# A change to a kernel

A Trainium2 kernel in raw Bass. Each change is traced through the code before it is run; then its result is given, and at the end why.

## The inputs

From the reference program:

~~~python
D_MODEL = 1024
BATCH = 1
SEQ = 256
DEPTH = 2
DEC_BATCH = 1
DEC_SEQ = 64
PAST_LEN = 256
CHUNK = 64
EPS = 1e-6
F32 = jnp.float32
D_RNN = 512
RNN_BLOCKS = 8
RNN_BLOCK = D_RNN // RNN_BLOCKS
CONV_W = 4
LRU_C = 8.0
D_POOL = 512
POOL_WINDOWS = (2, 4, 8, 16)
POOL_GROUPS = 4
POOL_GROUP = D_POOL // POOL_GROUPS
POOL_HIST = 15
N_HEADS = 8
HEAD_DIM = 64
ROT_DIM = HEAD_DIM // 4
ROPE_THETA = 500000.0
D_ATT = N_HEADS * 2 * HEAD_DIM
Q_BLOCK = 128
N_BRANCH = 3
IN_COLS = 2 * D_RNN + D_POOL + 3 * D_ATT + N_BRANCH * D_MODEL
PEER_HEADS = 8
D_KEY = 256
N_KEYS = 128
N_EXPERTS = N_KEYS * N_KEYS
PEER_TOPK = 16
PEER_BLOCK = 256
kernel_name = 'hybrid_rglru_pool_diffattn_peer_stream_step'
~~~

The reference program's inputs, by name, type and shape:

~~~text
x_prompt: float32 [1, 256, 1024]
x_sample: float32 [1, 64, 1024]
cache_k: float32 [2, 1, 256, 8, 2, 64]
cache_v: float32 [2, 1, 256, 8, 128]
state_conv: float32 [2, 1, 3, 512]
state_lru: float32 [2, 1, 512]
state_pool: float32 [2, 1, 15, 512]
norm1_g: float32 [2, 1024]
w_in: float32 [2, 1024, 7680]
conv_w: float32 [2, 4, 512]
conv_b: float32 [2, 512]
lru_wa: float32 [2, 8, 64, 64]
lru_ba: float32 [2, 512]
lru_wx: float32 [2, 8, 64, 64]
lru_bx: float32 [2, 512]
lru_L: float32 [2, 512]
pool_w: float32 [2, 4, 128, 128]
pool_scale: float32 [2, 512]
lam_q1: float32 [2, 64]
lam_k1: float32 [2, 64]
lam_q2: float32 [2, 64]
lam_k2: float32 [2, 64]
subln_g: float32 [2, 128]
proj_a: float32 [2, 512, 1024]
proj_b: float32 [2, 512, 1024]
proj_c: float32 [2, 1024, 1024]
w_out: float32 [2, 1024, 1024]
norm2_g: float32 [2, 1024]
peer_wq: float32 [2, 1024, 2048]
peer_subkeys: float32 [2, 2, 128, 128]
peer_u: float32 [2, 16384, 1024]
peer_v: float32 [2, 16384, 1024]
final_g: float32 [1024]
~~~

## The kernel

This version passes the check below. Parts that the changes do not touch are left out, as marked.

~~~python
from contextlib import ExitStack
import numpy as np
import concourse.bass as bass
from concourse import mybir
F32 = mybir.dt.float32
U32 = mybir.dt.uint32
ALU = mybir.AluOpType
ACT = mybir.ActivationFunctionType
AX_X = mybir.AxisListType.X
P = 128
DEPTH, D_MODEL, SEQ, DEC_SEQ, PAST = 2, 1024, 256, 64, 256
TOK = SEQ + DEC_SEQ
TILES = 3
TOKD = TILES * P
KC = D_MODEL // P
D_RNN = D_POOL = 512
RC = D_RNN // P
CONV_W, POOL_HIST, CHUNK = 4, 15, 64
HEADS, HD = 8, 64
# ... lines 20 to 24 left out
PH, NK, TOPK = 8, 128, 16
# ... lines 26 to 37 left out
ROW = dict(conv_state=0, pool_state=3, lru_state=18, conv_w=19, conv_b=23, lru_ba=24, lru_bx=25,
           lru_L=26, pool_scale=27)
NROW = 28
ST_CP, ST_PP, ST_CS, ST_PS, ST_LP, ST_LS = 0, 3, 18, 21, 36, 37
UNIT = 256
SLOTS = 5
# ... lines 44 to 50 stand in the diff
    + [x for h in range(PH - 2) for x in ((2, h), (1, h + 2))] + [(2, PH - 2), (2, PH - 1)]
UNITS = len(ORDER)
STEPS = [(n, g) for n, (t, _) in enumerate(ORDER) for g in range(PICKS_T[t] // GROUP)]
GROUPS = len(STEPS)
# ... lines 55 to 90 stand in the diff
    with ctx:
        def sb(name, shape, dt=F32):
            return ctx.enter_context(nc.sbuf_tensor(name, shape, dt))
        started = []
        def signal(name, per_layer, unit=1, start=0):
            s = Signal(ctx.enter_context(nc.semaphore(name)), per_layer, unit, start)
            if start:
                started.append(s)
            return s
        def landing(name, per_layer):
            return signal(name, per_layer, 16)
        def parts(name, size):
# ... lines 103 to 115 left out
            return cut
        X = sb("X", [P, TILES, D_MODEL])
# ... lines 118 to 130 stand in the diff
        SALL0 = cut(2 * PH, NK, at=0)
        HN0 = cut(D_MODEL)
# ... lines 133 to 135 left out
        CAND2 = cut(TOPK, TOPK)
        UVX = cut(ROW_UV)
# ... lines 138 to 145 stand in the diff
        RG = cut(RC, XC_W)
        IG = cut(RC, XC_W)
# ... lines 148 to 159 left out
        MT0 = cut(KC, P)
# ... lines 161 to 167 left out
        rows = cut(D_RNN, at=10672)
# ... lines 169 to 199 left out
        DG = GC[:, D_MODEL:D_MODEL + N_DG * CHUNK].rearrange("p (n c) -> p n c", n=N_DG)
# ... lines 201 to 216 left out
        IDX = sb("IDX", [P, 2, TOPK], U32)
# ... lines 218 to 225 left out
        ps = ctx.enter_context(nc.psum_tensor("ps", [P, 8 * 512], F32))
        def bank(i, a=0, b=512):
            return ps[:, i * 512 + a:i * 512 + b]
        setup = signal("setup", 0)
# ... lines 230 to 236 stand in the diff
        qkv_used = [signal(f"qkv_used{i}", HEADS // 2, start=1) for i in range(2)]
        cache_in = [landing(f"cache_in{i}", 2 * HEADS // 2) for i in range(2)]
        layer_done = signal("layer_done", 4, start=1)
# ... lines 240 to 249 left out
        nt_ev = signal("nt_ev", 2 * TILES * TURNS)
# ... lines 251 to 292 left out
        ga_ps = signal("ga_ps", GB * N_BRANCH)
# ... lines 294 to 304 stand in the diff
        mb_ev = signal("mb_ev", CHUNKS)
        mt_ready = signal("mt_ready", 1)
        xb_ps = signal("xb_ps", GB)
        xb_ev = signal("xb_ev", GB)
        x_done = signal("x_done", 2)
        wq012_in = [landing(f"wq012_in{i}", 1) for i in range(AHEAD)]
        wqh_in = landing("wqh_in", 2 * (PH - AHEAD))
        wqh_used = signal("wqh_used", 2 * (PH - AHEAD))
        pq_ps = signal("pq_ps", Q_BLOCKS)
        pq_ev = signal("pq_ev", Q_BLOCKS)
        sc_ps = signal("sc_ps", Q_BLOCKS)
        sc_ev = signal("sc_ev", Q_BLOCKS)
# ... lines 317 to 324 stand in the diff
        dg_ready = signal("dg_ready", PICKS)
        shifted = signal("shifted", 2)
# ... lines 327 to 334 stand in the diff
            def row(name, n=1):
                return rows[ROW[name]:ROW[name] + n, :]
            def diag(t, half):
                a = half * HD
                return t[a:a + HD, :, a:a + HD]
            def blocks(w, half):
                return w[l].rearrange("(c two) i j -> two i c j", two=2)[half]
# ... lines 342 to 365 left out
        small_in = landing("small_in", NSMALL)
        block = ctx.enter_context(nc.Block())
        @block.sync
        def _(sp):
            for t in range(2):
# ... lines 371 to 376 stand in the diff
                at = 0
                for k, src in enumerate(srcs):
                    c = src.shape[0] // P
                    i = sp.dma_start(W[:, slot, at:at + c, :], src.rearrange("(c p) n -> p c n", p=P))
                    at += c
                    i.then_inc(w_in_slot[slot].sem, 16)
            with sp.Fori(0, DEPTH) as l:
                def ff_unit(u):
# ... lines 385 to 399 stand in the diff
                with sp.Fori(0, HEADS // 2) as g:
                    for par in range(2):
                        h = g * 2 + par
                        sp.wait_ge(*qkv_used[par].at(l, g))
                        for part in range(3):
                            col = COL_Q + part * HEADS * HW + h * HW
                            sp.dma_start(
                                WQKV[par][:, :, part * HW:(part + 1) * HW],
                                w_in[l, :, bass.ds(col, HW)].rearrange("(c p) n -> p c n", p=P))\
# ... lines 409 to 411 left out
                            .then_inc(cache_in[par].sem, 16)
# ... lines 413 to 419 stand in the diff
                    sp.dma_start(two(W[:, slot].rearrange("p c n -> p (c n)")), src.rearrange("k p m -> p k m"))\
                        .then_inc(w_in_slot[slot].sem, 16)
                def half(i, src):
                    return sp.dma_start(WH[i].rearrange("p c n -> p (c n)"), src)
                for u in range(GB):
                    for b in range(5):
                        blocks(b, FF_USES[b] + u, merge_w[l, b, 2 * u:2 * u + 2])
                sp.wait_ge(*yt_ps.at(l, HEADS))
# ... lines 428 to 449 stand in the diff
                    half(5, query_w[l, 2 * AHEAD + n]).then_inc(wqh_in.sem, 16)
                def rest_out(u):
                    if u < 2:
                        for i in range(2 * u, 2 * u + 2):
# ... lines 454 to 476 stand in the diff
            sp.dma_start(y_sample[0], HN[2][0:DEC_SEQ, :]).then_inc(stored.sem, 16)
            sp.wait_ge(stored.sem, 3 * 16)
        @block.gpsimd
        def _(pool):
# ... lines 481 to 484 left out
            pool.memset(rows[:, :], 0.0).then_inc(setup.sem, 1)
# ... lines 486 to 501 left out
            pool.dma_start(PINV[:, :, :], pool_inv.partition_broadcast(P)).then_inc(loaded_t.sem, 16)
# ... lines 503 to 527 left out
            table = peer_uv.rearrange("l e d -> (l e) d")
            def gathers(l, n):
                t, first = ORDER[n][0], GROUP * STEPS.index((n, 0))
# ... lines 531 to 543 stand in the diff
                        rotary(l, g, par)
# ... lines 545 to 553 left out
                pool.drain().then_inc(layer_done.sem, 1)
                pool.wait_ge(*layer_done.at(l, 4))
        @block.tensor
        def _(pe):
            pe.wait_ge(setup.sem, 13)
            def norm_turn(l, n, tiles):
                for t in tiles:
                    pe.wait_ge(*hn_ready.at(l, n * TILES + t + 1))
                    for a in range(TURNS):
                        done = (n * TILES + t) * TURNS + a
                        if done >= 2:
                            pe.wait_ge(*nt_ev.at(l, done - 1))
                        for c in range(KC // TURNS):
                            i = pe.transpose(bank(TURN_BANK[n][t] + a, c * P, (c + 1) * P),
                                             HN[t][:, (a * KC // TURNS + c) * P:(a * KC // TURNS + c + 1) * P],
                                             ident[:, :])
                        i.then_inc(nt_ps.sem, 1)
            def qkv(l, h, par, tiles):
                for t in tiles:
# ... lines 573 to 584 left out
                    if t == TILES - 1:
                        pe.drain().then_inc(qkv_used[par].sem, 1)
            def gate(l, u, b):
                pe.wait_ge(*sga_ev.at(l, u * N_BRANCH + (b + 1 - N_BRANCH)))
                pe.wait_ge(*w_in_slot[b].at(l, FF_USES[b] + u + 1))
# ... lines 590 to 593 left out
                pe.drain().then_inc(w_used[b].sem, 1)
            def branches(l, u):
                pe.wait_ge(*m0_ev.at(l, u))
                pe.wait_ge(*w_in_slot[3].at(l, FF_USES[3] + u + 1))
# ... lines 598 to 601 left out
                pe.drain().then_inc(w_used[3].sem, 1)
                pe.wait_ge(*w_in_slot[4].at(l, FF_USES[4] + u + 1))
# ... lines 604 to 607 left out
                pe.drain().then_inc(w_used[4].sem, 1)
            def merged_turn(l, u):
# ... lines 610 to 614 left out
                                     ident[:, :])
# ... lines 616 to 651 stand in the diff
                    pe.wait_ge(*xb_ev.at(l, 1))
                pe.wait_ge(*w_in_slot[u % 2].at(l, BEFORE_REST[u % 2] + u // 2 + 1))
                for t in range(2):
                    for c in range(KC):
                        i = pe.matmul(two(bank(4 + u % 3, t * UNIT, (t + 1) * UNIT)), MT[:, c, t * P:(t + 1) * P],
                                      W2[u % 2][:, :, c, :], start=c == 0, stop=c == KC - 1)
                i.then_inc(xb_ps.sem, 1)
                pe.drain().then_inc(w_used[u % 2].sem, 1)
            def first_queries(l, h, k):
                if k == 0 and h >= 1:
                    pe.wait_ge(*sc_ev.at(l, h))
                if h >= AHEAD:
                    pe.wait_ge(*wqh_in.at(l, 2 * (h - AHEAD) + k + 1))
# ... lines 665 to 670 left out
                if k == 1:
                    i.then_inc(pq_ps.sem, 1)
                if h >= AHEAD:
                    pe.drain().then_inc(wqh_used.sem, 1)
# ... lines 675 to 679 left out
            def rest_queries(l, h):
                slot = h % 2
                pe.wait_ge(*sc_ev.at(l, PH + h - 1))
                pe.wait_ge(*w_in_slot[slot].at(l, BEFORE_Q[slot] + h // 2 + 1))
# ... lines 684 to 687 left out
                i.then_inc(pq_ps.sem, 1)
                pe.drain().then_inc(w_used[slot].sem, 1)
            def rest_scores(l, h):
                pe.wait_ge(*pq_ev.at(l, PH + h + 1))
# ... lines 692 to 696 left out
            def head(l, g, par, nxt):
# ... lines 698 to 751 left out
                pe.drain().then_inc(cache_free.sem, 1)
            def experts(l, s):
                t = ORDER[STEPS[s][0]][0]
                acc = ACC[t]
# ... lines 756 to 762 stand in the diff
                                for half in range(2):
                                    r = slice(half * CHUNK, (half + 1) * CHUNK)
                                    o = ((half + swap) % 2) * CHUNK
                                    n = (acc + 2 * half + d) * 512
# ... lines 767 to 774 stand in the diff
                    for k in range(2):
# ... lines 776 to 782 left out
                    pe.drain().then_inc(w_used[FF_SLOT[u]].sem, 1)
# ... lines 784 to 836 left out
                for u in range(GB):
                    branches(l, u)
                    if u + 1 < GB:
                        for b in range(N_BRANCH):
                            gate(l, u + 1, b)
# ... lines 842 to 858 stand in the diff
                    first_queries(l, 0, k)
# ... lines 860 to 866 stand in the diff
                    first_queries(l, 2, k)
                chunk(l, 2)
                first_scores(l, 2)
                for s in range(GROUPS):
# ... lines 871 to 877 left out
                    if h < PH:
                        if s % 4 < 2:
                            first_queries(l, h, s % 4)
                        if s % 4 == 2:
# ... lines 882 to 888 stand in the diff
                        if at == 0:
                            if h == 0:
                                pe.wait_ge(*nt_ev.at(l, 2 * TILES * TURNS))
# ... lines 892 to 897 stand in the diff
        def _(act):
            act.wait_ge(setup.sem, 13)
            act.wait_ge(loaded_x.sem, 4 * 16)
            def squares(tiles):
                for t in tiles:
                    act.activation(HN[t], X[:, t, :], ACT.Square, accum_out=ss[:, t:t + 1])
                    act.drain()
                    act.activation(sd[:, t:t + 1], ss[:, t:t + 1], ACT.Sqrt, bias=eps_c[:, :], scale=1.0 / D_MODEL)\
                        .then_inc(sq_done.sem, 1)
            def turned(l, n, tiles):
                for t in tiles:
                    for a in range(TURNS):
                        act.wait_ge(*nt_ps.at(l, (n * TILES + t) * TURNS + a + 1))
                        act.activation(HT[:, a * KC // TURNS:(a + 1) * KC // TURNS, t * P:(t + 1) * P],
                                       bank(TURN_BANK[n][t] + a).rearrange("p (c k) -> p c k", k=P), ACT.Copy)\
                            .then_inc(nt_ev.sem, 1)
# ... lines 914 to 946 left out
            def weights(l, s):
                act.wait_ge(*av_ready.at(l, s + 1))
                act.activation(GV[:, :], AV[:, :], ACT.Gelu).then_inc(gv_ready.sem, 1)
# ... lines 950 to 962 stand in the diff
                        n, c = 2 * u + k, 2 * j + k
                        act.wait_ge(*ff_ps.at(l, n + 1))
                        src = bank(4 + n % 2, 0, TOK)
# ... lines 966 to 972 left out
                        act.drain().then_inc(ff_ev.sem, 1)
# ... lines 974 to 978 left out
                act.drain()
# ... lines 980 to 990 left out
                act.drain()
                for c in range(RC):
                    act.activation(DEC[:, c, :], RG[:, c, :], ACT.Exp, scale=nsp[:, c:c + 1])
                act.drain()
                for c in range(RC):
                    act.activation(RG[:, c, :], RG[:, c, :], ACT.Tanh, scale=nsp[:, c:c + 1])
                act.drain().then_inc(decay.sem, 1)
# ... lines 998 to 1031 left out
                def chunk(c):
                    act.wait_ge(*cb_ps.at(l, c + 1))
                    if c >= 2:
                        act.wait_ge(*mb_ev.at(l, c - c % 2))
                    if c % 2 == 0:
                        act.activation(SG[:, 0:2, :], two(bank(4, 0, 2 * REST)), ACT.Sigmoid).then_inc(sb_ev.sem, 1)
                    else:
                        act.activation(SG[:, 2, :], bank(5, 0, REST), ACT.Sigmoid).then_inc(sb_ev.sem, 1)
                def first_queries(h):
                    act.wait_ge(*pq_ps.at(l, h + 1))
                    act.activation(QS[:, :, 0:P], two(bank(7, 0, 2 * P)), ACT.Copy).then_inc(pq_ev.sem, 1)
# ... lines 1043 to 1046 left out
                def rest_queries(h):
                    act.wait_ge(*pq_ps.at(l, PH + h + 1))
                    act.activation(QS[:, :, 0:UNIT], two(bank(4 + 2 * (h % 2))), ACT.Copy).then_inc(pq_ev.sem, 1)
                def rest_scores(h):
                    act.wait_ge(*sc_ps.at(l, PH + h + 1))
# ... lines 1052 to 1054 left out
                def shift(t):
                    act.wait_ge(*uv_free.at(l, DONE_T[t]))
# ... lines 1057 to 1061 left out
                act.wait_ge(*xa_ev.at(l, GB))
# ... lines 1063 to 1074 left out
                for s in range(GROUPS):
                    weights(l, s)
                    if s + AHEAD - 1 < CHUNKS:
                        chunk(s + AHEAD - 1)
                    h = AHEAD + s // 4
                    if h < PH:
                        if s % 4 == 2:
# ... lines 1082 to 1091 stand in the diff
                        rest_queries(h)
                    if 0 <= h < PH and at == 1:
# ... lines 1094 to 1100 left out
                    if s == BEGIN_T[1] + 1:
                        act.wait_ge(*x_done.at(l, 1))
                        squares([0])
                    if s * GROUP == DONE_T[1]:
                        shift(1)
# ... lines 1106 to 1111 stand in the diff
        @block.vector
        def _(dve):
            dve.wait_ge(setup.sem, 13)
            dve.wait_ge(loaded_x.sem, 4 * 16)
            def fence():
                dve.drain()
            def normed(l, n, t):
                dve.wait_ge(*sq_done.at(l, n * TILES + t + 1))
                dve.reciprocal(rstd[:, t:t + 1], sd[:, t:t + 1])
                fence()
                dve.wait_ge(*gain_in.at(l, n + 1))
                dve.scalar_tensor_tensor(out=HN[t], in0=X[:, t, :], scalar=rstd[:, t:t + 1],
                                         in1=G, op0=ALU.mult, op1=ALU.mult).then_inc(hn_ready.sem, 1)
            def head(l, g, par):
# ... lines 1126 to 1130 left out
                dve.drain().then_inc(kt_ev.sem, 1)
# ... lines 1132 to 1146 left out
                for t in range(TILES):
# ... lines 1148 to 1156 left out
                    dve.drain().then_inc(p_ready.sem, 1)
# ... lines 1158 to 1205 left out
            def indices(t, half):
# ... lines 1207 to 1232 left out
                dve.drain().then_inc(idx_ready.sem, 1)
            def gates(l, unit, half):
                dve.wait_ge(*gex_ready.at(l, unit + 1))
                dve.reciprocal(GRC[:, :], GSM[:, half:half + 1])
                fence()
                dve.tensor_scalar(GATE[:, :], GEX[:, half, :], GRC[:, :], None, ALU.mult)
                fence()
# ... lines 1240 to 1247 stand in the diff
                dve.wait_ge(*gv_ready.at(l, s + 1))
# ... lines 1249 to 1255 left out
                dve.drain().then_inc(wv_ready.sem, 1)
            def route(l, n, parts):
                t, h = ORDER[n]
                for part in parts:
                    if part == 0:
                        dve.wait_ge(*sc_ev.at(l, (PH if t else 0) + h + 1))
                        best_keys(t, h)
                    elif part == 1:
                        candidates()
                    elif part == 2:
                        best_pairs(l, n)
# ... lines 1267 to 1273 stand in the diff
                    dve.tensor_tensor(SG[:, 0:2, :], SG[:, 0:2, :], two(bank(6, 0, 2 * REST)), ALU.mult)
                    fence()
                    dve.tensor_tensor(SG[:, 0, :], SG[:, 0, :], SG[:, 1, :], ALU.add).then_inc(mb_ev.sem, 1)
                    fence()
                else:
                    dve.tensor_tensor(SG[:, 2, :], SG[:, 2, :], bank(5, REST, 2 * REST), ALU.mult)
                    fence()
                    dve.tensor_tensor(MT[:, dc, 0:REST], SG[:, 0, :], SG[:, 2, :], ALU.add).then_inc(mb_ev.sem, 1)
                    if c + 1 == CHUNKS:
                        fence()
                        dve.tensor_copy(MT[:, :, REST:2 * P], MT[:, :, P:REST]).then_inc(mt_ready.sem, 1)
            def rest_output(l, u):
                dve.wait_ge(*xb_ps.at(l, u + 1))
                x = X[:, 1:3, u * UNIT:(u + 1) * UNIT]
                dve.tensor_tensor(x, x, two(bank(4 + u % 3)), ALU.add).then_inc(xb_ev.sem, 1)
            def clear(t):
                dve.memset(ps[:, ACC[t] * 512:(ACC[t] + 4) * 512], 0.0).then_inc(acc_clear.sem, 1)
            def add_experts(l, t):
                dve.wait_ge(*uv_free.at(l, DONE_T[t]))
# ... lines 1293 to 1300 left out
                else:
# ... lines 1302 to 1310 stand in the diff
                    dve.tensor_tensor_reduce(LAMV[:, 2 * a, :], LAMV[:, 2 * a, :], LAMV[:, 2 * a + 1, :], 1.0, 0.0,
                                             ALU.mult, ALU.add, LD[:, a:a + 1])
                dve.tensor_tensor(SUBG[:, :], SUBG[:, :], LCON[:, 1:2], ALU.mult)
                dve.drain().then_inc(lam_dot.sem, 1)
# ... lines 1315 to 1326 left out
                dve.drain().then_inc(sp_in.sem, 1)
# ... lines 1328 to 1335 left out
                dve.wait_ge(*nt_ev.at(l, TILES * TURNS))
# ... lines 1337 to 1356 left out
                dve.drain().then_inc(xc_ready.sem, 1)
# ... lines 1358 to 1384 left out
                dve.drain().then_inc(oma.sem, 1)
# ... lines 1386 to 1406 left out
                dve.drain().then_inc(so_ready.sem, 1)
# ... lines 1408 to 1416 left out
                dve.drain().then_inc(sso_ready.sem, 1)
# ... lines 1418 to 1423 left out
                dve.drain().then_inc(on_ready.sem, 1)
                for u in range(GB):
# ... lines 1426 to 1434 left out
                    dve.tensor_tensor(M0[:, u * UNIT:(u + 1) * UNIT], sg[0], sg[2], ALU.add).then_inc(m0_ev.sem, 1)
                for n in range(GB):
                    dve.wait_ge(*xa_ps.at(l, n + 1))
                    x = X[:, 0, n * UNIT:(n + 1) * UNIT]
                    dve.tensor_tensor(x, x, bank(n, 0, UNIT), ALU.add).then_inc(xa_ev.sem, 1)
                fence()
                normed(l, 1, 0)
                clear(0)
                route(l, 0, range(4))
                chunk(l, 0)
                route(l, 1, range(4))
                for s in range(GROUPS):
                    n, g = STEPS[s]
                    t = ORDER[n][0]
                    if g == 0:
                        gates(l, n, n % 2)
# ... lines 1451 to 1461 stand in the diff
                        clear(1)
                    if s == BEGIN_T[2] - 2:
                        dve.wait_ge(*sc_ev.at(l, Q_BLOCKS))
                        dve.nop(nofuse=True)
                        clear(2)
                    if s * GROUP == DONE_T[1] + GROUP:
                        add_experts(l, 1)
                        dve.drain().then_inc(x_done.sem, 1)
                    if n + 2 < UNITS:
                        k = 4 * GROUP // PICKS_T[t]
                        route(l, n + 2, range(g * k, (g + 1) * k))
                    weigh(l, t, g, s)
# ... lines 1474 to 1487 stand in the diff
def constants():
    pos = np.concatenate([np.arange(SEQ), PAST + np.arange(DEC_SEQ), PAST + np.arange(DEC_SEQ)])
# ... lines 1490 to 1494 left out
    pool_inv = (1.0 / counts).astype(np.float32)
# ... lines 1496 to 1498 left out
def kernel(**inputs):
# ... lines 1500 to 1505 left out
    rows = {"peer_uv": _np.concatenate([inputs["peer_u"], inputs["peer_v"]], axis=-1)}
    def blocks(w):
        l, d, m = w.shape
# ... lines 1509 to 1514 stand in the diff
    for name, a in [(n, inputs[n]) for n in _INS] + list(constants().items()) + list(rows.items()):
        a = _np.ascontiguousarray(a)
        arrays[f"in_{name}_dram"] = a
        args.append(nc.dram_tensor(f"in_{name}_dram", a.shape, _mybir.dt.from_np(a.dtype), kind="ExternalInput").ap())
    for i, shape in enumerate(_OUTS):
        args.append(nc.dram_tensor(f"out_{i}_dram", shape, _mybir.dt.float32, kind="ExternalOutput").ap())
# ... lines 1521 to 1523 left out
~~~

## The check

Each version is built for the chip and then run in the instruction-level simulator with its race detector on. The run must end, and the outputs must be finite and agree with the reference within bounds. A version can fail by a data race, a semaphore race, a deadlock, NaN or inf, wrong values, a read of memory that it has not written, or a refusal by the build. The simulator fills memory that was never written with NaN and refuses most reads of bytes that still belong to an earlier tile. The race detector takes semaphore waits and drains, with what follows from them, as order. Queue order serves between TensorE's matmuls and transposes, except in the row-tile case below; on another engine it does not order a compute instruction's write after an earlier compute instruction's read, whatever the distance. It also counts as data races, when nothing orders them, two engines on one PSUM bank and 32-partition quadrant, reads included; two matmuls from different row tiles of one tiling mode into one bank and quadrant; and two Pool instructions in which different Q7 cores both read or both write the same 16 partitions, the cores being counted from each operand's start partition. A wait on an engine's compute instruction covers its earlier compute instructions. Most reads of SBUF or PSUM bytes last written under another tensor's name are refused, padding included.

## Change 1, to the kernel above

~~~diff
--- before.py
+++ after.py
@@ -44,7 +44,6 @@
 HB = D_RNN // UNIT
 GB = D_MODEL // UNIT
 GROUP = 4
-RING = 10
 ROW_UV = 2 * D_MODEL
 PICKS_T = (TOPK, TOPK, TOPK // 2)
 ORDER = [(0, h) for h in range(PH)] + [(1, 0), (1, 1)]\
@@ -55,36 +54,47 @@
 PICKS = GROUPS * GROUP
 DONE_T = [GROUP * (1 + max(s for s, (n, _) in enumerate(STEPS) if ORDER[n][0] == t)) for t in range(TILES)]
 BEGIN_T = [min(s for s, (n, _) in enumerate(STEPS) if ORDER[n][0] == t) for t in range(TILES)]
-RING_USES = [(PICKS - r + RING - 1) // RING for r in range(RING)]
+JOIN = [0] * 10 + [84, 160]
+SLOT_OF, PREV, NTH = [], [], []
+for _p in range(PICKS):
+    _last = [max([q for q in range(_p) if SLOT_OF[q] == r], default=r - len(JOIN)) if JOIN[r] <= _p else PICKS
+             for r in range(len(JOIN))]
+    _r = _last.index(min(_last))
+    PREV.append(max(_last[_r], -1))
+    NTH.append(SLOT_OF.count(_r))
+    SLOT_OF.append(_r)
+RING_USES = [SLOT_OF.count(r) for r in range(len(JOIN))]
 N_DG = 8
 ACC = (0, 0, 4)
 FF_UNITS = ((0, 0), (0, 1), (2, 0), (2, 1), (1, 0), (1, 1))
-FF_SLOT = (2, 0, 1, 3, 4, 2)
+FF_SLOT = (0, 2, 3, 4, 1, 0)
 FF_NTH = (0, 0, 0, 0, 0, 1)
-FF_USES = [1, 1, 2, 1, 1]
-BEFORE_OUT = [FF_USES[i] + GB for i in range(SLOTS)]
-BEFORE_REST = [BEFORE_OUT[i] + (i < GB) for i in range(SLOTS)]
+FF_USES = [2, 1, 1, 1, 1]
+BEFORE_REST = [FF_USES[i] + GB for i in range(SLOTS)]
 BEFORE_Q = [BEFORE_REST[i] + 2 for i in range(2)]
 SLOT_USES = [BEFORE_Q[i] + PH // 2 for i in range(2)] + BEFORE_REST[2:]
 CHUNKS = 2 * KC
+KEPT = 2
+BLOCK_OF = [KC - KEPT + i if i < KEPT else i - KEPT for i in range(KC)]
 REST = TOK - P
 CHUNK_W = ((0, 1, 3), (2, 4))
 AHEAD = 3
 OUT_STEP = CHUNKS - 2
-Q_STEP = OUT_STEP + GB + 3
+TURN_STEP = OUT_STEP + GB + 2
+Q_STEP = TURN_STEP + 2
 Q_BLOCKS = 2 * PH
 TURNS = 2
-TURN_BANK = ((2, 2, 2), (4, 4, 6))
+TURN_BANK = ((2, 2, 2), (2, 4, 6))
 class Signal:
     def __init__(self, sem, per_layer, unit=1, start=0):
         self.sem, self.per_layer, self.unit, self.start = sem, per_layer, unit, start
     def at(self, l, n):
         return self.sem, (l * self.per_layer + n) * self.unit + self.start
 def build(nc, x_prompt, x_sample, cache_k, cache_v, state_conv, state_lru, state_pool,
-          norm1_g, w_in, conv_w, conv_b, lru_wa, lru_ba, lru_wx, lru_bx, lru_L,
+          w_in, conv_w, conv_b, lru_wa, lru_ba, lru_wx, lru_bx, lru_L,
           pool_w, pool_scale, lam_q1, lam_k1, lam_q2, lam_k2, subln_g,
-          norm2_g, peer_subkeys,
-          final_g, rot_table, pool_inv, layer_consts, peer_uv, merge_w, out_w, query_w,
+          peer_subkeys,
+          rot_table, pool_inv, layer_consts, peer_uv, gains, merge_w, out_w, query_w,
           y_prompt, y_sample, k_prompt, v_prompt, conv_prompt, lru_prompt, pool_prompt,
           k_sample, v_sample, conv_sample, lru_sample, pool_sample):
     ctx = ExitStack()
@@ -118,13 +128,15 @@
         HT = sb("HT", [P, KC, TOKD])
         GC = sb("GC", [P, ROW_UV])
         G = GC[:, 0:D_MODEL]
+        def two(a):
+            return a.rearrange("p (k n) -> p k n", k=2)
         cut = parts("YT_SALL", 16 * TOK)
         YT = cut(16, TOK)
         SALL12 = cut(2, 2 * PH, NK, at=0)
         SHIFT = cut(D_MODEL)
         W = sb("W", [P, SLOTS, KC, UNIT])
         W2 = [W[:, i].rearrange("p c n -> p (c n)").rearrange("p (k c n) -> p k c n", k=2, c=KC) for i in range(SLOTS)]
-        WH = [W2[i // 2][:, i % 2] for i in range(6)]
+        WH = [W2[i][:, k] for i in (0, 1, 3) for k in range(2)]
         cut = parts("WQKV_E", 2 * KC * 3 * HW)
         WQKV = cut(2, KC * 3 * HW)
         WQKV = [WQKV[:, i, :].rearrange("p (c n) -> p c n", c=KC) for i in range(2)]
@@ -138,8 +150,9 @@
         cut = parts("MIX_RINGS", 8 * ROW_UV)
         MIX = cut(8, ROW_UV)
         HN = [HN0, MIX[:, 0, 0:D_MODEL], MIX[:, 0, D_MODEL:ROW_UV]]
-        UV = [MIX[:, i, :] for i in range(1, 5)] + [W[:, i].rearrange("p c n -> p (c n)") for i in (3, 4)]\
-            + [UVX] + [MIX[:, i, :] for i in (5, 6, 7)]
+        WF = [W[:, i].rearrange("p c n -> p (c n)") for i in range(SLOTS)]
+        UV = [MIX[:, i, :] for i in range(1, 5)] + [UVX] + [MIX[:, i, :] for i in (5, 6, 7)] + [WF[i] for i in (2, 4, 3, 1)]
+        OUTW = [two(x).rearrange("p k (c n) -> p k c n", c=KC) for x in (MIX[:, 1, :], MIX[:, 2, :], UVX, MIX[:, 0, :])]
         WQ012 = [MIX[:, i, :].rearrange("p (k c n) -> p k c n", k=2, c=KC) for i in (5, 6, 7)]
         XA = cut(RC, XA_W, at=0)
         XC = cut(RC, XC_W)
@@ -230,7 +243,7 @@
         loaded_x = landing("loaded_x", 0)
         loaded_t = landing("loaded_t", 0)
         gain_in = landing("gain_in", 2)
-        gain_used = signal("gain_used", 1)
+        gain_used = signal("gain_used", 2)
         w_in_slot = [landing(f"w_in_slot{i}", SLOT_USES[i]) for i in range(SLOTS)]
         w_used = [signal(f"w_used{i}", SLOT_USES[i], start=1) for i in range(SLOTS)]
         qkv_in = [landing(f"qkv_in{i}", 3 * HEADS // 2) for i in range(2)]
@@ -294,11 +307,12 @@
         sga_ev = signal("sga_ev", GB * N_BRANCH, start=N_BRANCH)
         pa_ps = signal("pa_ps", GB)
         m0_ev = signal("m0_ev", GB, start=1)
+        outw_in = [landing(f"outw_in{i}", 1) for i in range(GB)]
         mta_ps = signal("mta_ps", GB)
         mta_ev = signal("mta_ev", GB)
         xa_ps = signal("xa_ps", GB)
         xa_ev = signal("xa_ev", GB)
-        half_in = [landing(f"half_in{i}", KC) for i in range(5)]
+        half_in = [landing(f"half_in{i}", KC - KEPT) for i in range(5)]
         half_used = [signal(f"half_used{i}", KC) for i in range(5)]
         cb_ps = signal("cb_ps", CHUNKS)
         sb_ev = signal("sb_ev", CHUNKS)
@@ -317,8 +331,8 @@
         best_ready = signal("best_ready", UNITS)
         gex_ready = signal("gex_ready", UNITS)
         idx_ready = signal("idx_ready", UNITS)
-        uv_in = [landing(f"uv_in{i}", RING_USES[i]) for i in range(RING)]
-        uv_free = signal("uv_free", PICKS, start=RING)
+        uv_in = [landing(f"uv_in{i}", RING_USES[i]) for i in range(len(JOIN))]
+        uv_free = signal("uv_free", PICKS)
         av_ready = signal("av_ready", GROUPS)
         gv_ready = signal("gv_ready", GROUPS)
         wv_ready = signal("wv_ready", GROUPS)
@@ -327,8 +341,6 @@
         acc_clear = signal("acc_clear", TILES)
         y_ready = signal("y_ready", 0)
         stored = landing("stored", 0)
-        def two(a):
-            return a.rearrange("p (k n) -> p k n", k=2)
         def bcast(row):
             return row.partition_broadcast(P)
         def small_loads(l):
@@ -371,6 +383,7 @@
                 sp.dma_start(X[:, t, :], x_prompt[0, t * P:(t + 1) * P, :]).then_inc(loaded_x.sem, 16)
             sp.dma_start(X[0:CHUNK, 2, :], x_sample[0]).then_inc(loaded_x.sem, 16)
             sp.dma_start(X[CHUNK:P, 2, :], x_sample[0]).then_inc(loaded_x.sem, 16)
+            sp.dma_start(G, bcast(gains[0])).then_inc(gain_in.sem, 16)
             sp.wait_ge(setup.sem, 8)
             def unit(l, slot, n, srcs):
                 sp.wait_ge(*w_used[slot].at(l, n))
@@ -385,15 +398,14 @@
                     kind, j = FF_UNITS[u]
                     unit(l, FF_SLOT[u], FF_NTH[u],
                          [w_in[l, :, kind * D_RNN + j * UNIT:kind * D_RNN + (j + 1) * UNIT]])
-                for u in range(3):
-                    ff_unit(u)
+                ff_unit(0)
                 sp.wait_ge(*layer_done.at(l, 0))
-                sp.dma_start(G, bcast(norm1_g[l])).then_inc(gain_in.sem, 16)
+                sp.nop(nofuse=True)
                 loads = small_loads(l)
                 assert len(loads) == NSMALL
                 for dst, src in loads:
                     sp.dma_start(dst, src).then_inc(small_in.sem, 16)
-                for u in range(3, 3 * HB):
+                for u in range(1, 3 * HB):
                     ff_unit(u)
                 sp.wait_ge(*nt_ev.at(l, TILES * TURNS))
                 sp.nop(nofuse=True)
@@ -413,7 +425,9 @@
                         sp.dma_start(CV[par], cache_v[l, 0, :, h].rearrange("(t p) e -> p t e", p=P))\
                             .then_inc(cache_in[par].sem, 16)
                 sp.wait_ge(*gain_used.at(l, 1))
-                sp.dma_start(G, bcast(norm2_g[l])).then_inc(gain_in.sem, 16)
+                sp.nop(nofuse=True)
+                sp.dma_start(G, gains[bass.ds(l * 2 + 1, 1)].rearrange("a d -> (a d)").partition_broadcast(P))\
+                    .then_inc(gain_in.sem, 16)
                 def blocks(slot, n, src):
                     sp.wait_ge(*w_used[slot].at(l, n))
                     sp.nop(nofuse=True)
@@ -428,22 +442,24 @@
                 sp.nop(nofuse=True)
                 sp.wait_ge(*kv_stored.at(l, HEADS))
                 sp.nop(nofuse=True)
+                for u in range(GB):
+                    sp.dma_start(OUTW[u].rearrange("p k c n -> p k (c n)"),
+                                 out_w[l, 2 * u:2 * u + 2].rearrange("k p m -> p k m")).then_inc(outw_in[u].sem, 16)
                 for h in range(AHEAD):
                     sp.dma_start(WQ012[h].rearrange("p k c n -> p k (c n)"),
                                  query_w[l, 2 * h:2 * h + 2].rearrange("k p m -> p k m")).then_inc(wq012_in[h].sem, 16)
-                for u in range(GB):
-                    blocks(u, BEFORE_OUT[u], out_w[l, 2 * u:2 * u + 2])
                 def chunk_weights(c):
+                    dc = c // 2
                     for i in CHUNK_W[c % 2]:
-                        if c < 2:
-                            sp.wait_ge(*w_used[i // 2].at(l, BEFORE_REST[i // 2]))
+                        if dc == KEPT:
+                            sp.wait_ge(*half_used[(0, 0, 1, 1, 3)[i]].at(l, 1 + (0, 1, 0, 1, 0)[i]))
                         else:
-                            sp.wait_ge(*half_used[i].at(l, c // 2))
+                            sp.wait_ge(*half_used[i].at(l, dc))
                         sp.nop(nofuse=True)
-                        half(i, merge_w[l, i, c // 2]).then_inc(half_in[i].sem, 16)
+                        half(i, merge_w[l, i, BLOCK_OF[dc]]).then_inc(half_in[i].sem, 16)
                 def query_half(n):
                     if n == 0:
-                        sp.wait_ge(*w_used[2].at(l, BEFORE_REST[2]))
+                        sp.wait_ge(*half_used[3].at(l, KEPT))
                     else:
                         sp.wait_ge(*wqh_used.at(l, n))
                     sp.nop(nofuse=True)
@@ -454,23 +470,19 @@
                             sp.wait_ge(*half_used[i].at(l, KC))
                             sp.nop(nofuse=True)
                     blocks(u % 2, BEFORE_REST[u % 2] + u // 2, out_w[l, 2 * u:2 * u + 2])
-                for c in range(AHEAD):
-                    chunk_weights(c)
                 for s in range(4 * (PH - AHEAD)):
-                    if s + AHEAD < CHUNKS:
-                        chunk_weights(s + AHEAD)
                     if s % 4 < 2:
                         query_half(s // 4 * 2 + s % 4)
+                    if 2 * KEPT <= s + AHEAD + 1 < CHUNKS:
+                        chunk_weights(s + AHEAD + 1)
                     if 0 <= s - OUT_STEP + 1 < GB:
                         rest_out(s - OUT_STEP + 1)
                 for h in range(PH):
                     blocks(h % 2, BEFORE_Q[h % 2] + h // 2, query_w[l, 2 * h:2 * h + 2])
-                sp.wait_ge(*half_used[4].at(l, KC))
+                sp.wait_ge(*gain_used.at(l, 2))
                 sp.nop(nofuse=True)
-                sp.wait_ge(*wqh_used.at(l, 2 * (PH - AHEAD)))
-                sp.nop(nofuse=True)
-            sp.wait_ge(*layer_done.at(DEPTH, 0))
-            sp.dma_start(G, bcast(final_g)).then_inc(gain_in.sem, 16)
+                sp.dma_start(G, gains[bass.ds(l * 2 + 2, 1)].rearrange("a d -> (a d)").partition_broadcast(P))\
+                    .then_inc(gain_in.sem, 16)
             sp.wait_ge(y_ready.sem, 1)
             for t in range(2):
                 sp.dma_start(y_prompt[0, t * P:(t + 1) * P, :], HN[t]).then_inc(stored.sem, 16)
@@ -531,13 +543,23 @@
                 pool.wait_ge(*idx_ready.at(l, n + 1))
                 for j in range(PICKS_T[t]):
                     p = first + j
-                    if RING - AHEAD <= p < RING:
-                        pool.wait_ge(*pq_ps.at(l, p - (RING - AHEAD) + 1))
-                    pool.wait_ge(*uv_free.at(l, p + 1 - RING))
+                    r = SLOT_OF[p]
+                    if NTH[p] == 0:
+                        if r in (5, 6, 7):
+                            pool.wait_ge(*pq_ps.at(l, r - 4))
+                        if r in (8, 9):
+                            pool.wait_ge(*cb_ps.at(l, 2 * KEPT))
+                        if r == 10:
+                            pool.wait_ge(*half_used[4].at(l, KC))
+                            pool.nop(nofuse=True)
+                            pool.wait_ge(*wqh_used.at(l, 2 * (PH - AHEAD)))
+                        if r == 11:
+                            pool.wait_ge(*w_used[1].at(l, SLOT_USES[1]))
+                    else:
+                        pool.wait_ge(*uv_free.at(l, PREV[p] + 1))
                     pool.nop(nofuse=True)
-                    pool.indirect_dma_start(UV[p % RING], None, table,
-                                            bass.IndirectOffsetOnAxis(IDX[:, n % 2, j:j + 1], 0))\
-                        .then_inc(uv_in[p % RING].sem, 16)
+                    pool.indirect_dma_start(UV[r], None, table, bass.IndirectOffsetOnAxis(IDX[:, n % 2, j:j + 1], 0))\
+                        .then_inc(uv_in[r].sem, 16)
             with pool.Fori(0, DEPTH) as l:
                 with pool.Fori(0, HEADS // 2) as g:
                     for par in range(2):
@@ -616,36 +638,37 @@
                 i.then_inc(mta_ps.sem, 1)
             def first_output(l, n, cs):
                 for c in cs:
-                    i = pe.matmul(two(bank(n, 0, UNIT)), MT0[:, c, :], W2[n][:, :, c, :],
+                    i = pe.matmul(two(bank(n, 0, UNIT)), MT0[:, c, :], OUTW[n][:, :, c, :],
                                   start=c == 0, stop=c == KC - 1, skip_group_check=True)
                 if cs[-1] == KC - 1:
                     i.then_inc(xa_ps.sem, 1)
-                    pe.drain().then_inc(w_used[n].sem, 1)
-            def chunk(l, c):
+            def chunk(l, c, parts=(0, 1)):
                 dc = c // 2
-                if c >= 2:
-                    pe.wait_ge(*sb_ev.at(l, c - 1))
-                    pe.wait_ge(*mb_ev.at(l, c - 1))
-                def product(to, i, rows, moving):
+                def weights(i):
+                    if dc < KEPT:
+                        return W2[i][:, dc]
+                    pe.wait_ge(*half_in[i].at(l, dc - KEPT + 1))
+                    return WH[i]
+                def product(to, w, rows, moving):
                     for n, r in enumerate(rows):
-                        m = pe.matmul(to, WH[i][:, r, :], moving[:, r if moving is HT else r + off, P:TOK],
-                                      start=n == 0, stop=n == len(rows) - 1)
+                        m = pe.matmul(to, w[:, r, :], moving[:, r, P:TOK], start=n == 0, stop=n == len(rows) - 1)
                     return m
-                off = 0
-                if c % 2 == 0:
-                    for b in range(2):
-                        pe.wait_ge(*half_in[b].at(l, dc + 1))
-                        product(bank(4, b * REST, (b + 1) * REST), b, range(KC), HT).then_inc(half_used[b].sem, 1)
-                    pe.wait_ge(*half_in[3].at(l, dc + 1))
-                    product(bank(6, 0, REST), 3, range(RC), YT)
-                    product(bank(6, REST, 2 * REST), 3, range(RC, 2 * RC), YT).then_inc(half_used[3].sem, 1)
-                else:
-                    pe.wait_ge(*half_in[2].at(l, dc + 1))
-                    product(bank(5, 0, REST), 2, range(KC), HT).then_inc(half_used[2].sem, 1)
-                    pe.wait_ge(*half_in[4].at(l, dc + 1))
-                    off = 2 * RC
-                    product(bank(5, REST, 2 * REST), 4, range(HEADS), YT).then_inc(half_used[4].sem, 1)
-                pe.drain().then_inc(cb_ps.sem, 1)
+                if 0 in parts:
+                    if c >= 2:
+                        pe.wait_ge(*sb_ev.at(l, c - 1))
+                        pe.wait_ge(*mb_ev.at(l, c - 1))
+                    for b in ((0, 1), (2,))[c % 2]:
+                        product(bank((4, 4, 5)[b], (b % 2) * REST, (b % 2 + 1) * REST), weights(b), range(KC), HT)\
+                            .then_inc(half_used[b].sem, 1)
+                if 1 in parts:
+                    if c % 2 == 0:
+                        w = weights(3)
+                        product(bank(6, 0, REST), w, range(RC), YT)
+                        product(bank(6, REST, 2 * REST), w, range(RC, 2 * RC), YT).then_inc(half_used[3].sem, 1)
+                    else:
+                        product(bank(5, REST, 2 * REST), weights(4), range(HEADS), YT[:, 2 * RC:4 * RC, :])\
+                            .then_inc(half_used[4].sem, 1)
+                    pe.drain().then_inc(cb_ps.sem, 1)
             def rest_output(l, u):
                 pe.wait_ge(*mt_ready.at(l, 1))
                 if u == 3:
@@ -756,7 +779,7 @@
                 for p in range(s * GROUP, (s + 1) * GROUP, 2):
                     pe.wait_ge(*dg_ready.at(l, p + 2))
                     pe.nop(nofuse=True)
-                    pair = [(UV[(p + i) % RING][:, D_MODEL:ROW_UV], DG[:, (p + i) % N_DG, :]) for i in range(2)]
+                    pair = [(UV[SLOT_OF[p + i]][:, D_MODEL:ROW_UV], DG[:, (p + i) % N_DG, :]) for i in range(2)]
                     for a, b in ((pair[0], pair[1]),) if t < 2 else ((pair[0], pair[0]), (pair[1], pair[1])):
                         for d in range(2):
                             for swap, (v, w) in enumerate((a, b)):
@@ -767,8 +790,9 @@
                                     pe.matmul(ps[o:o + CHUNK, n:n + 512], w[r, :], v[r, d * 512:(d + 1) * 512],
                                               start=False, stop=False, skip_group_check=True)
                     pe.drain().then_inc(uv_free.sem, 2)
+            norm_turn(0, 0, range(2))
             with pe.Fori(0, DEPTH) as l:
-                norm_turn(l, 0, range(TILES))
+                norm_turn(l, 0, [2])
                 pe.wait_ge(*nt_ev.at(l, TILES * TURNS))
                 def ff(u):
                     pe.wait_ge(*w_in_slot[FF_SLOT[u]].at(l, FF_NTH[u] + 1))
@@ -842,17 +866,18 @@
                         merged_turn(l, u)
                 pe.wait_ge(*sga_ev.at(l, GB * N_BRANCH))
                 pe.wait_ge(*mta_ev.at(l, GB - 1))
-                for n in range(3):
-                    pe.wait_ge(*w_in_slot[n].at(l, BEFORE_OUT[n] + 1))
-                    if n < 2:
-                        first_output(l, n, range(KC - 2))
+                for n in range(2):
+                    pe.wait_ge(*outw_in[n].at(l, 1))
+                    first_output(l, n, range(KC - 2))
                 merged_turn(l, GB - 1)
+                pe.wait_ge(*outw_in[2].at(l, 1))
                 first_output(l, 2, range(KC - 2))
                 pe.wait_ge(*mta_ev.at(l, GB))
                 for n in range(3):
                     first_output(l, n, range(KC - 2, KC))
-                pe.wait_ge(*w_in_slot[3].at(l, BEFORE_OUT[3] + 1))
+                pe.wait_ge(*outw_in[3].at(l, 1))
                 first_output(l, 3, range(KC))
+                chunk(l, 0, [0])
                 norm_turn(l, 1, [0])
                 pe.wait_ge(*nt_ev.at(l, (TILES + 1) * TURNS))
                 for k in range(2):
@@ -860,7 +885,7 @@
                 first_scores(l, 0)
                 for k in range(2):
                     first_queries(l, 1, k)
-                chunk(l, 0)
+                chunk(l, 0, [1])
                 first_scores(l, 1)
                 chunk(l, 1)
                 for k in range(2):
@@ -882,7 +907,7 @@
                             first_scores(l, h)
                     if 0 <= s - OUT_STEP < GB:
                         rest_output(l, s - OUT_STEP)
-                    if s == OUT_STEP + GB + 1:
+                    if s == TURN_STEP:
                         norm_turn(l, 1, [1, 2])
                     h, at = divmod(s - Q_STEP, 2)
                     if 0 <= h < PH:
@@ -892,6 +917,10 @@
                             rest_queries(l, h)
                         else:
                             rest_scores(l, h)
+                    if s == GROUPS - 2:
+                        pe.wait_ge(*x_done.at(l, 2))
+                        norm_turn(l + 1, 0, [0])
+                norm_turn(l + 1, 0, [1])
                 pe.drain().then_inc(layer_done.sem, 1)
                 pe.wait_ge(*layer_done.at(l, 4))
         @block.scalar
@@ -950,13 +979,15 @@
                 act.wait_ge(*wv_ready.at(l, s + 1))
                 for j in range(GROUP):
                     p = s * GROUP + j
-                    act.wait_ge(*uv_free.at(l, p + 1 - N_DG))
+                    if p >= N_DG:
+                        act.wait_ge(*uv_free.at(l, p + 1 - N_DG))
                     act.activation(DG[:, p % N_DG, :], twins[:, 0:CHUNK], ACT.Copy, scale=WV[:, j:j + 1])\
                         .then_inc(dg_ready.sem, 1)
             squares([0, 1])
+            turned(0, 0, range(2))
             with act.Fori(0, DEPTH) as l:
                 squares([2])
-                turned(l, 0, range(TILES))
+                turned(l, 0, [2])
                 def ff(u):
                     kind, j = FF_UNITS[u]
                     for k in range(2):
@@ -1082,10 +1113,10 @@
                             first_queries(h)
                         if s % 4 == 3:
                             first_scores(h)
-                    if s == OUT_STEP + GB:
+                    if s == TURN_STEP - 1:
                         act.wait_ge(*xb_ev.at(l, GB))
                         squares([1, 2])
-                    if s == OUT_STEP + GB + 2:
+                    if s == TURN_STEP + 1:
                         turned(l, 1, [1, 2])
                     h, at = divmod(s - Q_STEP - 1, 2)
                     if 0 <= h < PH and at == 0:
@@ -1106,6 +1137,8 @@
                     if s * GROUP == DONE_T[1] + 2 * GROUP:
                         act.wait_ge(*x_done.at(l, 2))
                         squares([1])
+                    if s == GROUPS - 1:
+                        turned(l + 1, 0, range(2))
                 act.drain().then_inc(layer_done.sem, 1)
                 act.wait_ge(*layer_done.at(l, 4))
             squares([2])
@@ -1240,8 +1273,8 @@
             def dots(l, t, s):
                 for j in range(GROUP):
                     p = s * GROUP + j
-                    dve.wait_ge(*uv_in[p % RING].at(l, p // RING + 1))
-                    u = UV[p % RING][:, 0:D_MODEL]
+                    dve.wait_ge(*uv_in[SLOT_OF[p]].at(l, NTH[p] + 1))
+                    u = UV[SLOT_OF[p]][:, 0:D_MODEL]
                     dve.tensor_tensor_reduce(u, u, HN[t], 1.0, 0.0, ALU.mult, ALU.add, AV[:, j:j + 1])
                 dve.drain().then_inc(av_ready.sem, 1)
             def weigh(l, t, g, s):
@@ -1267,7 +1300,7 @@
                     else:
                         indices(t, n % 2)
             def chunk(l, c):
-                dc = c // 2
+                dc = BLOCK_OF[c // 2]
                 dve.wait_ge(*sb_ev.at(l, c + 1))
                 dve.nop(nofuse=True)
                 if c % 2 == 0:
@@ -1302,9 +1335,10 @@
                     dve.tensor_tensor(X[:, t, :], X[:, t, :], sums[0], ALU.add)
                     fence()
                     dve.tensor_tensor(X[:, t, :], X[:, t, :], sums[1], ALU.add)
+            for t in range(2):
+                normed(0, 0, t)
             with dve.Fori(0, DEPTH) as l:
-                for t in range(TILES):
-                    normed(l, 0, t)
+                normed(l, 0, 2)
                 dve.drain().then_inc(gain_used.sem, 1)
                 dve.wait_ge(*small_in.at(l, NSMALL))
                 for a in range(2):
@@ -1451,11 +1485,16 @@
                     dots(l, t, s)
                     if s + AHEAD - 2 < CHUNKS:
                         chunk(l, s + AHEAD - 2)
-                    if 0 <= s - OUT_STEP - 1 < GB:
-                        rest_output(l, s - OUT_STEP - 1)
-                    if s == OUT_STEP + GB + 1:
+                    if 0 <= s - OUT_STEP - 2 < GB:
+                        rest_output(l, s - OUT_STEP - 2)
+                    if s == TURN_STEP:
                         normed(l, 1, 1)
                         normed(l, 1, 2)
+                        dve.drain().then_inc(gain_used.sem, 1)
+                    if s == BEGIN_T[1] + 3:
+                        normed(l + 1, 0, 0)
+                    if s == GROUPS - 1:
+                        normed(l + 1, 0, 1)
                     if s == BEGIN_T[1]:
                         add_experts(l, 0)
                         dve.drain().then_inc(x_done.sem, 1)
@@ -1474,14 +1513,12 @@
                 add_experts(l, 2)
                 dve.drain().then_inc(layer_done.sem, 1)
                 dve.wait_ge(*layer_done.at(l, 4))
-            for t in range(TILES):
-                normed(DEPTH, 0, t)
+            normed(DEPTH, 0, 2)
             dve.drain().then_inc(y_ready.sem, 1)
 _INS = ['x_prompt', 'x_sample', 'cache_k', 'cache_v', 'state_conv', 'state_lru', 'state_pool',
-        'norm1_g', 'w_in', 'conv_w', 'conv_b', 'lru_wa', 'lru_ba', 'lru_wx', 'lru_bx', 'lru_L',
+        'w_in', 'conv_w', 'conv_b', 'lru_wa', 'lru_ba', 'lru_wx', 'lru_bx', 'lru_L',
         'pool_w', 'pool_scale', 'lam_q1', 'lam_k1', 'lam_q2', 'lam_k2', 'subln_g',
-        'norm2_g', 'peer_subkeys',
-        'final_g']
+        'peer_subkeys']
 _OUTS = [(1, 256, 1024), (1, 64, 1024),
          (2, 1, 256, 8, 2, 64), (2, 1, 256, 8, 128), (2, 1, 3, 512), (2, 1, 512), (2, 1, 15, 512),
          (2, 1, 64, 8, 2, 64), (2, 1, 64, 8, 128), (2, 1, 3, 512), (2, 1, 512), (2, 1, 15, 512)]
@@ -1509,6 +1546,8 @@
         return w.reshape(l, d // P, P, m // P, P).transpose(0, 3, 2, 1, 4).reshape(l, m // P, P, d)
     gates = [inputs["w_in"][:, :, COL_G + b * D_MODEL:COL_G + (b + 1) * D_MODEL] for b in range(N_BRANCH)]
     proj_ab = _np.concatenate([inputs["proj_a"], inputs["proj_b"]], axis=1)
+    rows["gains"] = _np.concatenate([*(inputs[n][l:l + 1] for l in range(DEPTH) for n in ("norm1_g", "norm2_g")),
+                                     inputs["final_g"].reshape(1, D_MODEL)])
     rows["merge_w"] = _np.stack([blocks(w) for w in (*gates, proj_ab, inputs["proj_c"])], axis=1)
     rows["out_w"] = blocks(inputs["w_out"])
     rows["query_w"] = blocks(inputs["peer_wq"])
~~~

### Trace

1. The diff, hunk by hunk.
- Constants: `RING` becomes the tables `SLOT_OF`, `PREV`, `NTH` over 12 slots. `FF_SLOT` and `FF_USES` change, `KEPT`/`BLOCK_OF` are new, `TURN_STEP` = 20, `Q_STEP` = 22, and `TURN_BANK[1]` goes from (4,4,6) to (2,4,6).
- Arguments: the three gain inputs become one `gains`.
- Buffers: `WH` uses W slots 0, 1, 3. `UV` uses MIX1-4, UVX, MIX5-7, W2, W4, W3, W1. `OUTW` is MIX1, MIX2, UVX, MIX0.
- Semaphores: `gain_used` 2 per layer, new `outw_in`, `half_in` 6 per layer, `uv_free` without a start.
- SP: gain loads move early, out weights go to `OUTW`, and the first two chunk pairs use weights left in W.
- Pool: new waits before first use of ring slots.
- PE: `chunk` has parts, part 0 of chunk 0 precedes the tile 0 turn, and next-layer turns sit at the loop end.
- ACT, DVE: the same shifts, with `normed(l + 1, 0, ...)` inside the step loop.
- Host: `gains` is concatenated and `_INS` shortened.

2. Step numbers. UNITS = 24 and GROUPS = 32 + 32 + 16 = 80, so PICKS = 320. `BEGIN_T` = [0, 32, 40]; `DONE_T` = [128, 304, 320].

3. Gains. Are the rows and counts right? Rows are norm1[0], norm2[0], norm1[1], norm2[1], final. The loads give `gain_in` 1 at the start, then row 2l+1 and row 2l+2. `normed(l, n, t)` asks for 2l+n+1, and `normed(DEPTH, 0, 2)` asks for 5, which row 4 (final) supplies. Each overwrite of G waits on `gain_used` at 2l+1 or 2l+2, drained by DVE after the last reader. Closed.

4. Ring tables. Picks 0 to 9 take slots 0 to 9. Pick 10 takes slot 0 with PREV 0 and waits `uv_free` >= 1. Pick 84 (step 21) takes slot 10; pick 160 (step 40) takes slot 11. Each PE pair adds 2, so PREV+1 is reached only once that pair has drained. DVE waits `NTH[p] + 1` on the slot's own semaphore. Closed.

5. First use of slots. Slots 5-7 wait `pq_ps` 1, 2, 3, the readers of WQ012[0..2]. Slots 8 and 9 (W2, W4) wait `cb_ps` 4, after chunk 3, the last kept reader of both. Slot 10 (W3) waits `half_used[4]` 8 and `wqh_used` 10, the last readers of WH[4] and WH[5]. Slot 11 (W1) waits `w_used[1]` 11 = 1+4+2+4, reached after rest query 7 at step 36, before pick 160 is needed. Closed.

6. Kept weights. After block load u = 3, W2[i] holds blocks 6 and 7, and `BLOCK_OF` = [6,7,0,1,2,3,4,5] agrees. At dc 2, WH[0] overwrites W2[0][0] after `half_used[0]` 1, WH[1] overwrites W2[0][1] after `half_used[0]` 2, WH[2] and WH[3] wait `half_used[1]` 1 and 2, and WH[4] waits `half_used[3]` 1. The query half WH[5] = W2[3][1] waits `half_used[3]` 2. All name the right readers. Closed.

7. Does SP deadlock? Iteration 0 waits for `half_used[3]` 2, from chunk 2 before the PE loop. Iteration 1 waits `wqh_used` 1, from PE step 0. Iteration 16 waits `wqh_used` 8, from PE step 13, before `rest_out(3)`, which PE needs at step 17. No cycle.

8. `OUTW` loads. They follow `yt_ps` HEADS and `kv_stored` HEADS. The other cuts of MIX_RINGS and the place of MT0 are partly left out, so nothing is claimed about early overlap. On the later side, gathers into MIX1, MIX2 and UVX need `idx_ready`, which DVE raises after `xa_ps` 4, and HN[1] is rewritten after `xb_ev` 4. Closed on that side.

9. Next-layer turns. PE at step 78 waits `x_done` 2, raised by DVE at step 77 after `add_experts(l, 1)` has read banks 0-3. `hn_ready` 6(l+1)+1 comes from step 35. Tile 1: ACT squares at 78, DVE normed at 79, PE turn after step 79, ACT `turned` after `weights(l, 79)`. PE needs nothing later than that. Closed.

10. The second-norm turn of tile 0. `TURN_BANK[1][0]` is now 2, so `norm_turn(l, 1, [0])` writes `bank(2 + a, ...)`, banks 2 and 3 on all 128 partitions. `turned` on ACT reads `bank(TURN_BANK[n][t] + a)`, the same two. Is anything else there at that moment?
DVE's printed lines, contiguous:
`normed(l, 1, 0)`
`clear(0)`
`route(l, 0, range(4))`
`clear(0)` is `dve.memset(ps[:, ACC[t] * 512:(ACC[t] + 4) * 512], 0.0)` with ACC[0] = 0: fp32 columns 0 to 2047, banks 0, 1, 2, 3.

11. What orders them? PE runs `chunk(l, 0, [0])` and then `norm_turn(l, 1, [0])`. The turn waits `hn_ready.at(l, 4)`, which is incremented by `scalar_tensor_tensor` in `normed`, before the memset in DVE's queue. That wait covers DVE's work up to `normed`, never the later memset. For done = 6 and 7 it also waits `nt_ev` 5 and 6, ACT counts from the first norm. No `acc_clear` wait stands in `norm_turn` or between the contiguous lines in front of it. The other way, `clear` waits for nothing: neither `nt_ps` nor `nt_ev` is awaited between `normed` and the memset. So both engines are released by the same event and write banks 2 and 3 with no edge between them.

12. Was there an edge before? With `TURN_BANK[1][0]` = 4 the turn used banks 4 and 5, disjoint from banks 0-3, so none was needed. The move avoids chunk 0's sigmoid sums in bank 4, which now precede the turn. The earlier DVE reads of banks 2 and 3 in the `xa_ev` adds are covered by `hn_ready`; only the memset is uncovered.

13. Consequences. The Trainium skill's PSUM page says a TensorE write and a VectorE access on one bank and quadrant collide, with no arbitration. ACT's read of banks 2 and 3 is likewise unordered with the memset. On some schedules zeros could replace transposed values, or transposes remain in the accumulator, but the missing order exists on every schedule, starting in layer 0.

14. Remaining: `first_output` uses banks 0-3 and `xa_ps` orders DVE behind it. DVE's rest outputs at steps 16-19 meet ACT's squares at 19. The tile 1 and 2 turn at step 20 uses banks 4-7 after `xb_ev` 4, while `clear(2)` comes at step 38. These close.

15. Weighing. Rings, kept weights, gains and cross-layer turns hold on the printed lines. The one fault is the tile 0 turn moved into banks that `clear(0)` zeroes with no wait either way. It is independent of timing and met in the first layer, so the forecast is a data race on PSUM banks 2 and 3 between the PE transposes (and ACT's reads) and the DVE memset.

Verdict before the run: it fails with a data race (chance of passing: 4 in 100).

### Result

The version failed with a data race.

~~~text
PsumBankConflict: PSUM bank conflict (core 0): PE WRITE(ps) and the earlier DVE WRITE(ps) both use PSUM bank 2, partitions 0-31, and nothing orders them: the earlier instruction is DVE instruction #340 and engine PE is only synchronized with DVE instructions through #339.
Prior Instruction I-10668 : DVE Memset out=[dt.float32@ps_set:[[4096, 128], [1, 2048]]] mode=Const constant=0  update:S[acc_clear]++1
Current Instruction I-4454 :  PE Matmult wait:S[nt_ev]>=R[PE_tmp_3497] out=[dt.float32@ps_set+1024:[[4096, 128], [1, 128]]] in=[dt.float32@ident_set:[[128, 128], [1, 128]], dt.float32@WQKV_E_set+2048:[[6144, 128], [1, 128]]] start_tensor_calc=True stop_tensor_calc=True is_transpose=True tile_size=(128, 128) tile_position=(0, 0) 
~~~

## Trying a fix

Steps 10 and 11 found it: the message's DVE Memset with `acc_clear` is `clear(0)`, and its PE transpose into `ps+1024`, bank 2, is `norm_turn(l, 1, [0])`. PE covers DVE only through #339, not memset #340. DVE must wait until ACT has emptied banks 2 and 3.

~~~diff
--- before.py
+++ after.py
@@ -1474,4 +1474,6 @@
                 fence()
                 normed(l, 1, 0)
+                dve.wait_ge(*nt_ev.at(l, (TILES + 1) * TURNS))
+                dve.nop(nofuse=True)
                 clear(0)
                 route(l, 0, range(4))
~~~

Count 8 of `nt_ev` is ACT's last copy of the tile 0 turn, itself behind both PE turns, so the memset follows every access to banks 2 and 3. `normed` has released PE beforehand, and PE awaits the same count before its first query, so no cycle shows. Later `nt_ev` increments follow the counted ones. The remaining risk is a second fault in the large change, hidden behind this early stop or resting on left-out lines. Chance of passing: 77 in 100.

The patched version deadlocked.

~~~text
DeadlockException: Deadlock detected!
simulate(): machine quiescent with 6 timeline(s) still parked — deadlock:
  Core 0: ACT waits for DVE, DVE waits for ACT.
  The program has branches, so an instruction said to be still to come may never run.
  Core 0: ACT is stuck at I-8888 (RegisterAlu, just before kernel.py:984): wv_ready (Sem232) is 24 and must be >= 25. DVE I-10826 (Drain, just before kernel.py:1278) adds 1 on each pass of its loop, and DVE is stuck in that loop at I-11692; 79 more instructions would add to it.
  Core 0: DVE is stuck at I-11692 (TensorCopy, kernel.py:1204): sc_ev (Sem213) is 8 and must be >= 9. ACT I-8250 (Activation, kernel.py:1076) adds 1 on each pass of its loop, and ACT is stuck in that loop at I-8888; 15 more instructions would add to it.
[cut]
~~~

### A second try, on top of the first

The first fault is gone; a deadlock it hid shows. In step 24 DVE runs `route(l, n + 2, ...)` for unit 8, (1, 0), which needs `sc_ev` 9, before `weigh`, which raises `wv_ready` to 25. ACT runs `weights(l, s)` first, needing that 25, and reaches `rest_scores(0)` only after it. Its branch uses `s - Q_STEP - 1`, so with `Q_STEP` 22 the scores fall in step 24. The change set this off: `Q_STEP = TURN_STEP + 2` replaced the old 21. `rest_scores(7)` likewise moved to step 38, where `clear(2)` awaits `sc_ev` 16 before `weigh`. A repair must bring the scores one step earlier; `Q_STEP` serves PE and ACT and cures both places.

~~~diff
--- before.py
+++ after.py
@@ -82,5 +82,5 @@
 OUT_STEP = CHUNKS - 2
 TURN_STEP = OUT_STEP + GB + 2
-Q_STEP = TURN_STEP + 2
+Q_STEP = TURN_STEP + 1
 Q_BLOCKS = 2 * PH
 TURNS = 2
~~~

The scores now come in ACT's steps 23 and 37, ahead of DVE's waits in 24 and 38. PE's first rest query moves to step 21 and needs `nt_ev` 12, which the same `turned` call gives as the 11 that step 20 already awaits. That call needs `uv_free` only up to 80 and gathers only up to 77, both from step 19. The cut message and later, unrun steps leave the risk of another fault. Chance of passing: 80 in 100.

The patched version passed the check.

The run confirms both patches together; a chip did not run them. They cure the race and the deadlock. `clear(0)` gives up overlap with the turn, and `Q_STEP` returns to 21. "DVE must wait" and "A repair must bring the scores one step earlier" are too strong: other turn banks, or later `sc_ev` waits on DVE, could serve. "the 11 that step 20 already awaits" is false: for done = 11, PE awaits 10. The places of ACT's `turned` call for tile 0 and of `experts` in PE's step stand in left-out lines, so for these the tries rest on the passing run.

## Why change 1 failed

The check's own rule decides the race: two engines on one PSUM bank and quadrant need an order. The Trainium skill's PSUM page states the hazard, a collision without arbitration. Before the change the turn used banks 4 and 5, which `clear(0)` does not touch. A chip can be harmed by a collision, or by zeros landing on the transposed values (not run).

The deadlock has its own rule: inside one loop step, a wait that stands on its engine before that engine's own signal, on which it indirectly depends, can never be met. ACT's share of a step starts with `weights`, which needs DVE's `weigh` of that step, so what ACT gives after `weights` cannot serve a DVE wait ahead of that `weigh`. With the old offset of 21 ACT gave both awaited scores one step before DVE asked for them.

The trace in hindsight. Steps 10 and 11 decided the race, and the message confirms bank 2 and the missing edge.

Step 14 is false: "`clear(2)` comes at step 38. These close." With `Q_STEP` 22 its wait for `sc_ev` 16 and ACT's `weights(l, 38)` block each other. This cycle is traced, not run, since the program stopped earlier.

Step 15 is false: "The one fault". The run with the race mended stopped at step 24 in a deadlock that the race had hidden.

Step 8 left early `OUTW` overlap open on left-out lines; the passing run of the patched version found none.

To carry over. When a change moves a transpose or matmul to other PSUM banks, list every access of the other engines to those banks and find, for each pair, an order one way or the other. When it also shifts a step constant, recount each cross-engine wait inside one loop step against the position of the producer.
